# A change to a kernel

A Trainium2 kernel in Tile for eight cores. Each change is traced through the code before it is run; then its result is given, and at the end why.

## The inputs

From the reference program:

~~~python
D_MODEL = 2048
BATCH = 1
SEQ = 256
DEPTH = 1
CHUNK = 64
HEAD_DIM = 128
SWA_Q_HEADS = 8
SWA_KV_HEADS = 2
WINDOW = 128
WINDOW_CHUNKS = WINDOW // CHUNK
SB_HEADS = 8
SB_BLOCK = 128
DN_HEADS = 8
DN_CONV = 4
SWA_Q_W = SWA_Q_HEADS * HEAD_DIM
SWA_KV_W = SWA_KV_HEADS * HEAD_DIM
SB_W = SB_HEADS * HEAD_DIM
DN_W = DN_HEADS * HEAD_DIM
IN_WIDTHS = (SWA_Q_W, SWA_KV_W, SWA_KV_W,
             SB_W, SB_W, SB_W,
             3 * DN_W, DN_HEADS, DN_HEADS, DN_W,
             D_MODEL, D_MODEL, D_MODEL)
N_IN = sum(IN_WIDTHS)
N_GROUPS = 4
EXPERTS_PER_GROUP = 8
N_EXPERTS = N_GROUPS * EXPERTS_PER_GROUP
TOP_K = 2
D_EXPERT = 512
MOE_BLOCK = 128
PLE_DIM = 256
kernel_name = "hybrid_swa_stickbreak_gdn_hiermoe"
~~~

The reference program's inputs, by name, type and shape, before any split over the cores:

~~~text
x: bfloat16 [1, 256, 2048]
p: bfloat16 [1, 1, 256, 256]
mix_norm: bfloat16 [1, 2048]
w_in: bfloat16 [1, 2048, 14864]
swa_q_norm: bfloat16 [1, 128]
swa_k_norm: bfloat16 [1, 128]
swa_sinks: bfloat16 [1, 8]
sb_q_norm: bfloat16 [1, 128]
sb_k_norm: bfloat16 [1, 128]
dn_conv: bfloat16 [1, 4, 3072]
dn_a_log: bfloat16 [1, 8]
dn_dt_bias: bfloat16 [1, 8]
dn_out_norm: bfloat16 [1, 128]
w_branch_a: bfloat16 [1, 1024, 2048]
w_branch_b: bfloat16 [1, 1024, 2048]
w_branch_c: bfloat16 [1, 1024, 2048]
w_out: bfloat16 [1, 2048, 2048]
ffn_norm: bfloat16 [1, 2048]
w_group: bfloat16 [1, 2048, 4]
b_group: bfloat16 [1, 4]
w_router: bfloat16 [1, 2048, 32]
b_router: bfloat16 [1, 32]
w_e_gate: bfloat16 [1, 32, 2048, 512]
w_e_up: bfloat16 [1, 32, 2048, 512]
w_e_down: bfloat16 [1, 32, 512, 2048]
ple_norm: bfloat16 [1, 2048]
w_ple_gate: bfloat16 [1, 2048, 2048]
w_ple_proj: bfloat16 [1, 256, 2048]
~~~

## The kernel

This version passes the check below. Parts that the changes do not touch are left out, as marked.

~~~python
from contextlib import ExitStack
import numpy as np
import concourse.bass as bass
from concourse import mybir
A = mybir.AluOpType
F = mybir.ActivationFunctionType
AX = mybir.AxisListType
BF = mybir.dt.bfloat16
FH = mybir.dt.float16
FF = mybir.dt.float32
U32 = mybir.dt.uint32
ALL8 = ("core_a", "core_b", "hbm")
GROUPS = [list(range(8))]
NEG = -1.0e30
CAP = 64
RING = 13
WP2 = 4
DEBUG = False
O_AQ, O_AK, O_AV = 0, 1024, 1280
O_BQ, O_BK, O_BV = 1536, 2560, 3584
O_CQ, O_CK, O_CV = 4608, 5632, 6656
O_CA, O_CB, O_CZ = 7680, 7688, 7696
O_G = 8720
def input_shard_spec():
    return {
        "w_branch_a": (None, None, ALL8),
        "w_branch_b": (None, None, ALL8),
        "w_branch_c": (None, None, ALL8),
        "w_out": (None, None, ALL8),
        "w_ple_gate": (None, None, ALL8),
        "w_ple_proj": (None, None, ALL8),
        "w_e_gate": (None, ALL8, None, None),
# ... lines 33 to 47 left out
    for t, lo, n in ((0, 0, 128), (1, 128, 256)):
# ... lines 49 to 55 left out
class Sched:
    def __init__(self, filler):
        self.t, self.filler, self.done, self.live = 0.0, filler, set(), []
    def add(self, gen):
        self.live.append([0.0, None, gen])
    def fill(self):
        try:
            r = next(self.filler)
        except StopIteration:
            return False
        if isinstance(r, str):
            self.done.add(r)
        else:
            self.t += r
        return True
    def run(self):
        while self.live:
            for c in self.live:
                if c[0] <= self.t and (c[1] is None or c[1] in self.done):
                    c[1] = None
                    try:
                        r = next(c[2])
                    except StopIteration:
                        self.live.remove(c)
                        break
                    if isinstance(r, str):
                        c[1] = r
                    else:
                        self.t += r[0]
                        c[0] = self.t + r[1]
                    break
            else:
                if not self.fill():
                    w = [c[0] for c in self.live if c[1] is None or c[1] in self.done]
                    self.t = max(self.t, min(w))
def kernel(tc, ins, outs):
# ... lines 92 to 94 left out
    def dbg(name, ap, dt=FF):
        if not DEBUG:
            return
        shape = list(ap.shape)
        d = nc.dram_tensor("dbg_" + name, shape, dt)
        idx = tuple(slice(None) for _ in shape)
        nc.gpsimd.dma_start(d[idx], ap)
# ... lines 102 to 109 left out
    ):
# ... lines 111 to 113 left out
        def psum(name, shape=(128, 512), dt=FF):
            return pp.tile(list(shape), dt, name=name, tag="m")
        def psum_t(name, shape, dt):
            return pt.tile(list(shape), dt, name=name, tag="t")
        def psum_f(name, shape=(128, 256), dt=FF):
            return pf.tile(list(shape), dt, name=name, tag="f")
        def big(shape, dt, name):
            return bp.tile(list(shape), dt, name=name, tag="big")
        def k2(shape, name, dt=FF):
            return mp.tile(list(shape), dt, name=name, tag="k2", bufs=7)
        def k3(shape, name):
            return mp.tile(list(shape), FF, name=name, tag="k3", bufs=3)
# ... lines 126 to 128 left out
        cst = cp.tile([128, 1344], BF, name="cst")
        grow = cp.tile([16, 128], BF, name="grow")
        grow2 = cp.tile([17, 128], BF, name="grow2")
        sc_b = cp.tile([128, 3], BF, name="sc_b")
# ... lines 133 to 138 left out
        for k, nm in enumerate(("swa_q_norm", "swa_k_norm", "sb_q_norm", "sb_k_norm", "dn_out_norm")):
            (nc.scalar if k < 3 else nc.gpsimd).dma_start(grow2[k:1 + k, :], ins[nm][:, :])
        for k, nm in ((1, "dn_a_log"), (2, "dn_dt_bias"), (0, "swa_sinks")):
            nc.gpsimd.dma_start(sc_b[:, k:k + 1], ins[nm][0, bass.ds(pid, 1)].partition_broadcast(128))
        nc.gpsimd.dma_start(cst[:, 512:1344], cdram[:, 512:1344])
        xown = sp.tile([128, 2, 256], BF, name="xown")
# ... lines 145 to 149 left out
        ones = cp.tile([128, 128], FF, name="ones")
        nc.vector.memset(ones[:], 1.0)
        eps6 = cp.tile([128, 1], FF, name="eps6")
        nc.vector.memset(eps6[:], 1e-6)
        ones_b = cp.tile([128, 128], BF, name="ones_b")
        nc.gpsimd.memset(ones_b[:], 1.0)
        w_in = ins["w_in"]
        def wslice(dst, off):
            nc.sync.dma_start(dst, w_in[0, :, bass.ds(off, dst.shape[2])].rearrange("(c p) n -> p c n", p=128))
        def wtile(name, shape=(128, 16, 256)):
            return wp.tile(list(shape), BF, name=name, tag="w")
# ... lines 161 to 164 left out
        wab = cp.tile([128, 16, 16], BF, name="wab")
# ... lines 166 to 180 left out
        for grp in ("ab", "c"):
            w = wtile("w_br" + grp)
            for i, b in enumerate(grp):
                w_br[b] = w[:, 8 * i:8 * i + 8, :]
                nc.sync.dma_start(w_br[b], ins["w_branch_" + b][0].rearrange("(c p) n -> p c n", p=128))
        w_out = wtile("w_out")
        nc.sync.dma_start(w_out[:], ins["w_out"][0].rearrange("(c p) n -> p c n", p=128))
        moe_w = {}
        moe_list = []
        for e in range(4):
            for m, nm in (("g", "w_e_gate"), ("u", "w_e_up")):
                for h in range(2):
                    moe_list.append(((m, e, h), (128, 8, 512), ins[nm][0, e, h * 1024:(h + 1) * 1024, :]))
            for h in range(2):
                moe_list.append((("d", e, h), (128, 4, 1024), ins["w_e_down"][0, e, :, h * 1024:(h + 1) * 1024]))
        def moe_load(lo, hi, pool):
            for key, shape, src in moe_list[lo:hi]:
                w = pool.tile(list(shape), BF, name="we_%s%d%d" % key, tag="w")
                n = shape[1] // 4
                for i in range(4):
                    nc.sync.dma_start(w[:, i * n:(i + 1) * n, :], src.rearrange("(c p) n -> p c n", p=128)[:, i * n:(i + 1) * n, :])
                moe_w[key] = w
        E = mybir.EngineType
        order_guard = ExitStack()
        order_guard.enter_context(tc.manual_schedule(engines={E.PE, E.Activation, E.DVE}))
        ident = cp.tile([128, 128], FF, name="ident")
        upper = cp.tile([128, 128], FF, name="upper")
# ... lines 208 to 210 left out
        gcol = cp.tile([128, 16], FF, name="gcol")
        nc.vector.tensor_copy(gcol[:], gps[:])
        def rstd_of(dst, src, scale):
            nc.scalar.activation(dst, src, F.Ln, bias=eps6[:], scale=scale)
            nc.scalar.activation(dst, dst, F.Exp, scale=-0.5)
        xhi = big([128, 16, 256], FH, "xhi")
        xlo = big([128, 16, 256], FH, "xlo")
        junk = xlo[:].rearrange("p (a k) n -> p a (k n)", a=2).bitcast(BF)
        ssq = cp.tile([128, 2], FF, name="ssq")
# ... lines 220 to 232 left out
        rstd = cp.tile([128, 2], FF, name="rstd")
# ... lines 234 to 236 left out
        dg = mp.tile([128, 2, 128], FF, name="dg")
        for t in range(2):
            nc.vector.tensor_scalar(dg[:, t, :], ident[:], rstd[:, t:t + 1], None, A.mult)
        def mm4(ps, w, xx, k0, first, last):
            for k in range(k0, k0 + 4):
                nc.tensor.matmul(ps, lhsT=w[:, k, :], rhs=xx[:, k, :], start=(first and k == 0), stop=(last and k == 15))
        def proj(w, lo, evac, name="psj"):
            ps = psum_f(name)
            for h in range(2 if lo else 1):
                for k0 in range(0, 16, 4):
                    mm4(ps[:], w, (xhi, xlo)[h], k0, h == 0, h == (1 if lo else 0))
                    if k0 < 12 or h < lo:
                        yield 0.53
            evac(ps)
            yield 0.53
        def run_all(g):
            for _ in g:
                pass
        rB = mp.tile([128, 256], FF, name="rB")
# ... lines 256 to 259 left out
        gcol2 = cp.tile([128, 17], FF, name="gcol2")
        def conv(s):
            def ev(ps):
                nc.vector.tensor_mul(cpad[:, s, 3:259], ps[:], rB[:])
                cw = gcol2[:, 5 + 4 * s:9 + 4 * s]
                nc.scalar.activation(cy[:, s, :], cpad[:, s, 0:256], F.Copy, scale=cw[:, 0:1])
                for j in range(1, 4):
                    nc.vector.scalar_tensor_tensor(cy[:, s, :], cpad[:, s, j:j + 256], cw[:, j:j + 1], cy[:, s, :], A.mult, A.add)
                nc.scalar.activation(cs[:, s, :], cy[:, s, :], F.Silu)
            return ev
# ... lines 270 to 282 left out
        for t in range(2):
            for h, xx in enumerate((xhi, xlo)):
                for k in range(16):
                    nc.tensor.matmul(abps[:, t, :], lhsT=xx[:, k, t * 128:(t + 1) * 128], rhs=wab[:, k, :], start=(h == 0 and k == 0), stop=(h == 1 and k == 15))
        ab = cp.tile([128, 2, 2], FF, name="ab")
        for t in range(2):
            for h in range(2):
                nc.vector.tensor_scalar(ab[:, t, h:h + 1], abps[:, t, bass.ds(pid + 8 * h, 1)], rstd[:, t:t + 1], None, A.mult)
        nc.scalar.preload_act_table_set("natural_log_exp_and_others")
        gath = {}
        def gather(src, nm, dst):
            with tc.collective(replica_groups=GROUPS, shared_outs=[dst], sems=1) as cc:
                (recv,) = cc.sems
                inc = cc.remote_dma_broadcast_einops(dst, src, remote_sem=recv, repeat="R p f -> S p R f")
                cc.wait_inc(recv, inc, acquire=[dst])
        scf = cp.tile([128, 3], FF, name="scf")
        oc_t = mp.tile([128, 256], FF, name="oc")
        zg = mp.tile([128, 256], FF, name="zg")
        def gdn():
# ... lines 302 to 304 left out
            ea = cp.tile([128, 1], FF, name="ea")
            nc.scalar.activation(ea[:], scf[:, 1:2], F.Exp)
            av = cp.tile([128, 2], FF, name="av_")
            nc.vector.tensor_scalar(av[:], ab[:, :, 0], scf[:, 2:3], None, A.add)
            sp1 = cp.tile([128, 2], FF, name="sp1")
            nc.scalar.activation(sp1[:], av[:], F.Abs)
            nc.scalar.activation(sp1[:], sp1[:], F.Exp, scale=-1.0)
            nc.scalar.activation(sp1[:], sp1[:], F.Ln, bias=1.0)
            g = cp.tile([128, 2], FF, name="g")
            nc.vector.scalar_tensor_tensor(g[:], av[:], 0.0, sp1[:], A.max, A.add)
            nc.vector.tensor_scalar(g[:], g[:], ea[:], -1.0, A.mult, A.mult)
            beta = cp.tile([128, 2], FF, name="beta")
# ... lines 317 to 320 left out
            nbeta = cp.tile([128, 2], FF, name="nbeta")
            nc.vector.tensor_scalar_mul(nbeta[:], beta[:], -1.0)
            ug = mp.tile([128, 2, 128], FF, name="ug")
# ... lines 324 to 337 left out
            gc = cp.tile([128, 2], FF, name="gc")
            nc.vector.tensor_copy(gc[:], gp2[:, 256:258])
            ngc = cp.tile([128, 2], FF, name="ngc")
            nc.vector.tensor_scalar_mul(ngc[:], gc[:], -1.0)
            gcb = mp.tile([128, 2, 128], FF, name="gcb")
            nc.vector.tensor_copy(gcb[:].rearrange("p a b -> p (a b)"), gp2[:, 0:256])
            dT = mp.tile([128, 2, 128], FF, name="dT")
            dS = mp.tile([128, 2, 128], FF, name="dS")
# ... lines 346 to 353 left out
            P = k2([128, 2, 2, 128], "P")
# ... lines 355 to 360 left out
            TT = mp.tile([128, 2, 128], FF, name="TT", bufs=2)
# ... lines 362 to 364 left out
            for it in range(6):
# ... lines 366 to 374 left out
                if it == 0:
# ... lines 376 to 378 left out
                    egb = mp.tile([128, 128], FF, name="egb")
                    nc.scalar.activation(egb[:], gcb[:, 1, :], F.Exp)
                    kbs = cp.tile([128, 2], FF, name="kbs")
                    nc.scalar.activation(kbs[:], gc[:], F.Exp)
                    nc.vector.tensor_mul(kbs[:], kbs[:], nbeta[:])
                    kss = cp.tile([128, 1], FF, name="kss")
                    nc.vector.tensor_sub(kss[:], gcb[:, 0, 127:128], gc[:, 0:1])
                    nc.scalar.activation(kss[:], kss[:], F.Exp)
                elif it == 1:
# ... lines 388 to 391 left out
                    kb1 = mp.tile([128, 128], FF, name="kb1")
                    nc.vector.tensor_scalar(kb1[:], pkv[:, 1, :], kbs[:, 1:2], None, A.mult)
                    ks0 = mp.tile([128, 128], FF, name="ks0")
                    nc.scalar.activation(ks0[:], pkv[:, 0, :], F.Copy, scale=kss[:])
                    vb = mp.tile([128, 2, 128], FF, name="vb")
                    for n in range(2):
                        nc.scalar.activation(vb[:, n, :], pkv[:, 2 + n, :], F.Copy, scale=beta[:, n:n + 1])
                elif it == 2:
# ... lines 400 to 403 left out
                    aT = mp.tile([128, 2, 128], FF, name="aT")
                    nc.vector.tensor_mul(aT[:], qkps[:], dT[:])
                    qe = mp.tile([128, 128], FF, name="qe")
# ... lines 407 to 411 left out
                TTn = mp.tile([128, 2, 128], FF, name="TT", bufs=2)
                nc.vector.tensor_add(TTn[:], ps2[:], TT[:])
                P, TT = Pn, TTn
# ... lines 415 to 417 left out
            u0 = mp.tile([128, 128], FF, name="u0")
# ... lines 419 to 421 left out
            nw1 = mp.tile([128, 128], FF, name="nw1")
# ... lines 423 to 426 left out
            S1 = mp.tile([128, 128], FF, name="S1")
# ... lines 428 to 435 left out
            v1 = mp.tile([128, 128], FF, name="v1")
# ... lines 437 to 451 left out
        vv = mp.tile([128, 2, 256], FF, name="vv")
        sc = 128.0 ** -0.5
        def norm_qk(raw, gq, gk):
            sq = k2([128, 2, 256], "sq")
            nc.scalar.activation(sq[:], raw[:], F.Square)
            yield 0.0, 0.8
            ps = psum("psn", (128, 512))
            nc.tensor.matmul(ps[:], lhsT=ones[:], rhs=sq[:], start=True, stop=True)
            rs = k2([128, 2, 256], "rs")
            rstd_of(rs[:].rearrange("p a b -> p (a b)"), ps[:], 1.0 / 128)
            qk = k2([128, 2, 256], "qk")
            for s, gg in enumerate((gq, gk)):
                nc.vector.scalar_tensor_tensor(qk[:, s, :], raw[:, s, :], gcol2[:, gg:gg + 1], rs[:, s, :], A.mult, A.mult)
            yield 1.05, 2.1
            z = psum("zz", (128, 384))
            nc.tensor.matmul(z[:, 0:128], lhsT=qk[:, 0, 0:128], rhs=qk[:, 1, 0:128], start=True, stop=True)
            nc.tensor.matmul(z[:, 128:384], lhsT=qk[:, 0, 128:256], rhs=qk[:, 1, 0:256], start=True, stop=True)
            return z
        def attn_out(src, vcol, o):
            ps = psum_t("pT", [128, 3, 128], FF)
            for b in range(3):
                nc.tensor.transpose(ps[:, b, :], src[:, b * 128:(b + 1) * 128], ident[:])
            pT = mp.tile([128, 3, 128], FF, name="pT", bufs=2)
            nc.scalar.copy(pT[:], ps[:])
            yield 0.8, 0.6
            yield "v"
            ps = psum("po", (128, 256))
            vs = slice(vcol, vcol + 128)
            nc.tensor.matmul(ps[:, 0:128], lhsT=vv[:, 0, vs], rhs=pT[:, 0, :], start=True, stop=True)
            nc.tensor.matmul(ps[:, 128:256], lhsT=vv[:, 0, vs], rhs=pT[:, 1, :], start=True, stop=False)
            nc.tensor.matmul(ps[:, 128:256], lhsT=vv[:, 1, vs], rhs=pT[:, 2, :], start=False, stop=True)
            nc.scalar.copy(o, ps[:])
            yield 0.8, 0.0
        oh_ = {b: mp.tile([128, 256 if b != "c" else 512], FH, name="ohead_" + b) for b in "abc"}
        evab = big([128, 2, 8 * 256], FH, "evab")
        evs = {"b": evab[:, 0, :].rearrange("p (r f) -> p r f", r=8), "a": evab[:, 1, :].rearrange("p (r f) -> p r f", r=8)}
        def branch_b():
            yield "b"
            z = yield from norm_qk(raws["b"], 2, 3)
            zc = mp.tile([128, 384], FF, name="zc", tag="zt", bufs=3)
            nc.vector.scalar_tensor_tensor(zc[:], z[:], sc, mask_b, A.mult, A.add)
            zs = mp.tile([128, 384], FF, name="zs", tag="zt", bufs=3)
            nc.scalar.activation(zs[:], zc[:], F.Abs)
            nc.scalar.activation(zs[:], zs[:], F.Exp, scale=-1.0)
            nc.scalar.activation(zs[:], zs[:], F.Ln, bias=1.0)
            yield 0.8, 2.0
            nc.vector.scalar_tensor_tensor(zs[:], zc[:], 0.0, zs[:], A.max, A.add)
            zcum = mp.tile([128, 384], FF, name="zcum", tag="zt", bufs=3)
            rv = slice(127, None, -1)
            nc.vector.tensor_tensor_scan(zcum[:, rv], zs[:, rv], zs[:, rv], 0.0, A.add, A.max)
            yield 0.0, 0.6
            rv = slice(383, 127, -1)
            nc.vector.tensor_tensor_scan(zcum[:, rv], zs[:, rv], zs[:, rv], 0.0, A.add, A.max)
            yield 0.0, 0.6
            nc.vector.tensor_sub(zc[:], zc[:], zcum[:])
            nc.scalar.activation(zs[:], zc[:], F.Exp)
            yield 0.0, 1.2
            yield from attn_out(zs, 0, oh_["b"][:])
            gather(oh_["b"][:], "evb", evs["b"])
        def branch_a():
            yield "a"
            z = yield from norm_qk(raws["a"], 0, 1)
            zc = mp.tile([128, 384], FF, name="zca", tag="zt", bufs=3)
            nc.vector.scalar_tensor_tensor(zc[:], z[:], sc, mask_a, A.mult, A.add)
            mx = cp.tile([128, 2], FF, name="mx")
            nc.vector.reduce_max(mx[:, 0:1], zc[:, 0:128], axis=AX.X)
            nc.vector.reduce_max(mx[:, 1:2], zc[:, 128:384], axis=AX.X)
            nmx = cp.tile([128, 2], FF, name="nmx")
            nc.vector.tensor_scalar(nmx[:], mx[:], scf[:, 0:1], -1.0, A.max, A.mult)
            den = cp.tile([128, 2], FF, name="den")
            es = cp.tile([128, 2], FF, name="es")
            yield 0.8, 1.2
            for t, (lo, hi) in enumerate(((0, 128), (128, 384))):
                nc.scalar.activation(zc[:, lo:hi], zc[:, lo:hi], F.Exp, bias=nmx[:, t:t + 1], accum_out=den[:, t:t + 1])
                nc.scalar.activation(es[:, t:t + 1], scf[:, 0:1], F.Exp, bias=nmx[:, t:t + 1])
            yield 0.0, 1.0
            nc.vector.tensor_add(den[:], den[:], es[:])
            nc.vector.reciprocal(den[:], den[:])
            for t, (lo, hi) in enumerate(((0, 128), (128, 384))):
                nc.vector.tensor_scalar(zc[:, lo:hi], zc[:, lo:hi], den[:, t:t + 1], None, A.mult)
            yield 0.0, 0.8
            yield from attn_out(zc, 128, oh_["a"][:])
            gather(oh_["a"][:], "eva", evs["a"])
        raws, gates = {}, {}
        def filler():
            for nm, ww in (("b", ((0, w_bq), (1, w_bk))), ("a", ((1, w_ak), (0, w_aq)))):
                raws[nm] = raw = k2([128, 2, 256], "raw")
                for s, w in ww:
                    yield from proj(w, 1, lambda ps: nc.vector.tensor_mul(raw[:, s, :], ps[:], rB[:]))
                yield nm
                if nm == "b":
                    yield from own_x()
            for t in range(2):
                ps = psum_f("psv2")
                for i, w in enumerate((w_bv, w_av)):
                    for k in range(16):
                        nc.tensor.matmul(ps[:, i * 128:(i + 1) * 128], lhsT=xhi[:, k, t * 128:(t + 1) * 128], rhs=w[:, k, :], start=(k == 0), stop=(k == 15))
                        if k % 8 == 7 and (i, k) != (1, 15):
                            yield 0.53
                nc.scalar.activation(vv[:, t, :], ps[:], F.Copy, scale=rstd[:, t:t + 1])
                yield 0.53
            yield "v"
            yield from proj(w_cz, 1, lambda ps: nc.vector.tensor_mul(zg[:], ps[:], rB[:]))
            yield "z"
            for b in range(3):
                gates["abc"[b]] = gt = k2([128, 2, 256], "gate")
                for c in range(2):
                    yield from proj(w_g[b][:, :, c * 128:(c + 1) * 128], 0, lambda ps: nc.vector.tensor_mul(gt[:, c, :], ps[:], rB[:]))
        xoT = sp.tile([128, 2, 256], FF, name="xoT")
        def own_x():
            pso = psum_f("pso", [128, 2, 256], BF)
            for c in range(2):
                for t in range(2):
                    nc.tensor.transpose(pso[:, c, t * 128:(t + 1) * 128], xown[:, t, c * 128:(c + 1) * 128], ident_b)
            nc.scalar.copy(xoT[:], pso[:])
            yield 0.3
        S = Sched(filler())
        S.add(gdn())
        S.add(branch_b())
        S.add(branch_a())
        S.run()
        moe_load(0, 12, wp)
        bias_b = cp.tile([128, 36], BF, name="bias_b")
        nc.gpsimd.dma_start(bias_b[:, 0:32], ins["b_router"][0, :].partition_broadcast(128))
        nc.gpsimd.dma_start(bias_b[:, 32:36], ins["b_group"][0, :].partition_broadcast(128))
        me_dram = nc.inline_tensor(np.arange(32, dtype=np.float32).reshape(8, 4), name="me4")
        me4 = cp.tile([128, 4], FF, name="me4")
        nc.gpsimd.dma_start(me4[:], me_dram[bass.ds(pid, 1), :].squeeze(0).partition_broadcast(128))
        wr_b = sp.tile([128, 2, 36], BF, name="wr_b")
        nc.gpsimd.dma_start(wr_b[:, :, 0:32], ins["w_router"][0].rearrange("(c p) n -> p c n", p=128))
        nc.gpsimd.dma_start(wr_b[:, :, 32:36], ins["w_group"][0].rearrange("(c p) n -> p c n", p=128))
        gob = cp.tile([4, 128], BF, name="gob")
        for k, nm in enumerate(("ffn_norm", "ple_norm")):
            nc.gpsimd.dma_start(gob[2 * k:2 * k + 2, :], ins[nm][0, bass.ds(pid * 256, 256)].rearrange("(c p) -> c p", p=128))
        pj_b = sp.tile([128, 2, 256], BF, name="pj_b")
        nc.gpsimd.dma_start(pj_b[:], ins["w_ple_proj"][0].rearrange("(c p) n -> p c n", p=128))
        ptok = sp.tile([128, 2, 256], BF, name="ptok")
        nc.gpsimd.dma_start(ptok[:], ins["p"][0, 0].rearrange("(t p) n -> p t n", p=128))
        while S.fill():
            if "z" in S.done and "zdone" not in S.done:
                S.done.add("zdone")
                nc.scalar.preload_act_table_set("sigmoid_and_others")
                emit_c = True
# ... lines 595 to 597 left out
                nc.vector.tensor_mul(oc_t[:], oc_t[:], zg[:])
                och = oh_["c"]
                nc.scalar.copy(och[:, 0:256], oc_t[:])
                nc.vector.tensor_sub(och[:, 256:512], oc_t[:], och[:, 0:256])
                evc = big([128, 8, 512], FH, "evc")
                gather(och[:], "evc", evc[:])
        dbg("oa", oh_["a"][:], FH)
        dbg("ob", oh_["b"][:], FH)
        dbg("oc", oh_["c"][:, 0:256], FH)
        for b in "bac":
            nc.scalar.activation(gates[b][:], gates[b][:], F.Sigmoid)
        mrg = k2([128, 2, 256], "mrg")
        mrg_h = mp.tile([128, 2, 256], FH, name="mrg_h")
        for i, b in enumerate("bac"):
            ps = psum("psm", (128, 2, 256))
            for c in range(2):
                if b != "c":
                    rhs = [evs[b][:, k, :] for k in range(8)]
                else:
                    rhs = [evc[:, k, 0:256] for k in range(8)] + [evc[:, k, 256:512] for k in range(8)]
                for k, r in enumerate(rhs):
                    nc.tensor.matmul(ps[:, c, :], lhsT=w_br[b][:, k % 8, c * 128:(c + 1) * 128], rhs=r, start=(k == 0), stop=(k == len(rhs) - 1))
            if i == 0:
                nc.vector.tensor_mul(mrg[:], ps[:], gates[b][:])
            else:
                t2 = k2([128, 2, 256], "t2")
                nc.vector.tensor_mul(t2[:], ps[:], gates[b][:])
                nc.vector.tensor_add((mrg if i == 1 else mrg_h)[:], mrg[:], t2[:])
        nc.scalar.preload_act_table_set("natural_log_exp_and_others")
        dbg("mrg", mrg_h[:], FH)
        mg = big([128, 8, 512], FH, "mg")
        gather(mrg_h[:].rearrange("p a b -> p (a b)"), "mg", mg[:])
        mstack.close()
        mo = ostack.enter_context(tc.sbuf_pool(name="moe", bufs=1, reuse_waits="tile"))
        tp = ostack.enter_context(tc.sbuf_pool(name="tmp2", bufs=2, reuse_waits="tile"))
        wp2 = ostack.enter_context(tc.sbuf_pool(name="wring2", bufs=WP2, reuse_waits="tile"))
        moe_load(12, 12 + WP2, wp2)
        moe_load(12 + WP2, 24, wp)
        w_pg = wtile("w_pg")
        nc.sync.dma_start(w_pg[:], ins["w_ple_gate"][0].rearrange("(c p) n -> p c n", p=128))
        def warm(n):
            ps = psum_f("warm", (128, 512))
            for _ in range(n):
                nc.tensor.matmul(ps[:], lhsT=cst[:, 0:128], rhs=cst[:, 0:512], start=True, stop=True)
        gown = cp.tile([128, 4], FF, name="gown")
# ... lines 643 to 645 left out
        wrg = mo.tile([128, 2, 36], FF, name="wrg")
        for c in range(2):
            nc.vector.tensor_scalar(wrg[:, c, :], wr_b[:, c, :], gown[:, c:c + 1], None, A.mult)
        bias_f = cp.tile([128, 36], FF, name="bias_f")
        nc.vector.tensor_copy(bias_f[:], bias_b[:])
        LG = mo.tile([128, 2, 40], FF, name="LG")
        nc.vector.memset(LG[:], NEG)
        posm = mo.tile([128, 128], BF, name="posm")
        nc.vector.scalar_tensor_tensor(posm[:], ident_b, -257.0, upper_b, A.mult, A.add)
        iota_m = mo.tile([128, CAP], BF, name="iota_m")
        nc.vector.tensor_scalar_add(iota_m[:], iota, -256.0)
        warm(12)
        x1T = mo.tile([128, 2, 256], FF, name="x1T")
        x1sq = tp.tile([128, 2, 256], FF, name="x1sq", bufs=1)
        hg = tp.tile([128, 2, 256], BF, name="hg", bufs=1)
        for c in range(2):
            ps = psum("psx1", (128, 256))
            for k in range(16):
                nc.tensor.matmul(ps[:], lhsT=w_out[:, k, c * 128:(c + 1) * 128], rhs=mg[:, k // 2, (k % 2) * 256:(k % 2 + 1) * 256], start=(k == 0), stop=(k == 15))
            nc.vector.tensor_add(x1T[:, c, :], ps[:], xoT[:, c, :])
            nc.vector.tensor_scalar(hg[:, c, :], x1T[:, c, :], gown[:, c:c + 1], None, A.mult)
            nc.scalar.activation(x1sq[:, c, :], x1T[:, c, :], F.Square)
        dbg("x1T", x1T[:])
# ... lines 669 to 675 left out
        lp = mo.tile([128, 2, 37], FF, name="lp")
        nc.vector.tensor_copy(lp[:, :, 0:36], pl[:, :, 0:36])
        nc.vector.tensor_copy(lp[:, :, 36], pq[:])
        evl = mo.tile([128, 8, 74], FF, name="evl")
        gather(lp[:].rearrange("p a b -> p (a b)"), "evl", evl[:])
        ph = psum_t("ph", [128, 2, 256], BF)
        for c in range(2):
            for t in range(2):
                nc.tensor.transpose(ph[:, t, c * 128:(c + 1) * 128], hg[:, c, t * 128:(t + 1) * 128], ident_b)
        htok = tp.tile([128, 2, 256], BF, name="htok", bufs=1)
        nc.scalar.copy(htok[:], ph[:])
        evh = big([128, 8, 512], BF, "evh")
        gather(htok[:].rearrange("p a b -> p (a b)"), "evh", evh[:])
        pps = psum_t("pps", [128, 2, 256], BF)
        for c in range(2):
            for t in range(2):
                nc.tensor.transpose(pps[:, c, t * 128:(t + 1) * 128], ptok[:, t, c * 128:(c + 1) * 128], ident_b)
        pT = tp.tile([128, 2, 256], BF, name="pT_", bufs=1)
        nc.scalar.copy(pT[:], pps[:])
        pp_s = mo.tile([128, 2, 256], FF, name="pp_s")
        ps = psum("pspp", (128, 2, 256))
# ... lines 697 to 700 left out
        x1p = mo.tile([128, 2, 256], FF, name="x1p")
        for c in range(2):
            nc.vector.tensor_scalar(x1p[:, c, :], x1T[:, c, :], gown[:, 2 + c:3 + c], None, A.mult)
        L = mo.tile([128, 2, 37], FF, name="L")
        nc.vector.reduce_sum(L[:].rearrange("p a b -> p (a b)"), evl[:].rearrange("p r f -> p f r"), axis=AX.X)
        r2 = cp.tile([128, 2], FF, name="r2")
        rstd_of(r2[:], L[:, :, 36], 1.0 / 2048)
        for t in range(2):
            nc.vector.scalar_tensor_tensor(LG[:, t, 0:36], L[:, t, 0:36], r2[:, t:t + 1], bias_f[:], A.mult, A.add)
        gm = mo.tile([128, 2, 8], FF, name="gm")
        gi = mo.tile([128, 2, 8], U32, name="gi")
        em = mo.tile([128, 2, 8], FF, name="em")
        ei = mo.tile([128, 2, 8], U32, name="ei")
        ML = mo.tile([128, 2, 32], FF, name="ML")
# ... lines 715 to 718 left out
        nh = mo.tile([128, 2, 4], FF, name="nh")
        nc.vector.tensor_tensor(nh[:], iota[:, 0:4].unsqueeze(1).broadcast_to([128, 2, 4]), gi[:, :, 0:1].broadcast_to([128, 2, 4]), A.not_equal)
        for t in range(2):
            nc.vector.scalar_tensor_tensor(ML[:, t, :].rearrange("p (g e) -> p g e", e=8), nh[:, t, :].unsqueeze(2).broadcast_to([128, 4, 8]), NEG, LG[:, t, 0:32].rearrange("p (g e) -> p g e", e=8), A.mult, A.add)
# ... lines 723 to 726 left out
        Ej = mo.tile([128, 2, 2, 4], FF, name="Ej")
        for t in range(2):
            nc.vector.tensor_tensor(Ej[:, t], me4[:].unsqueeze(1).broadcast_to([128, 2, 4]), ei[:, t, 0:2].unsqueeze(2).broadcast_to([128, 2, 4]), A.is_equal)
        Mb = mo.tile([128, 2, 4], BF, name="Mb")
        nc.vector.tensor_add(Mb[:], Ej[:, :, 0, :], Ej[:, :, 1, :])
# ... lines 732 to 734 left out
        nc.tensor.matmul(ppos[:, 1, :], lhsT=posm[:], rhs=Mb[:, 1, :], start=False, stop=True)
        Dp = mo.tile([128, 8, CAP], BF, name="Dp")
        nc.vector.tensor_tensor(Dp[:], iota_m[:].unsqueeze(1).broadcast_to([128, 8, CAP]), ppos[:].rearrange("p t e -> p (t e)").unsqueeze(2).broadcast_to([128, 8, CAP]), A.is_equal)
        for t in range(2):
            nc.scalar.activation(evh[:, :, t * 256:(t + 1) * 256], evh[:, :, t * 256:(t + 1) * 256], F.Copy, scale=r2[:, t:t + 1])
        xs = big([128, 16, 4 * CAP], BF, "xs")
        for c in range(0, 16, 2):
            ps = psum("pxs", (128, 2, 4 * CAP))
            for d in range(2):
                for t in range(2):
                    lo = t * 256 + d * 128
                    nc.tensor.matmul(ps[:, d, :], lhsT=evh[:, c // 2, lo:lo + 128], rhs=Dp[:, t * 4:t * 4 + 4, :].rearrange("p e s -> p (e s)"), start=(t == 0), stop=(t == 1))
            if c % 4:
                nc.vector.tensor_copy(xs[:, c:c + 2, :], ps[:])
            else:
                nc.scalar.copy(xs[:, c:c + 2, :], ps[:])
        gex = mo.tile([128, 2, 4], FF, name="gex")
        ngm = cp.tile([128, 2], FF, name="ngm")
        nc.vector.tensor_scalar_mul(ngm[:], gm[:, :, 0], -1.0)
        gsum = cp.tile([128, 2], FF, name="gsum")
        for t in range(2):
            nc.scalar.activation(gex[:, t, :], LG[:, t, 32:36], F.Exp, bias=ngm[:, t:t + 1], accum_out=gsum[:, t:t + 1])
        w12 = cp.tile([128, 2, 2], FF, name="w12")
        w2 = cp.tile([128, 2], FF, name="w2")
# ... lines 759 to 761 left out
        w1 = cp.tile([128, 2], FF, name="w1")
# ... lines 763 to 767 left out
        Wt = mo.tile([128, 2, 4], FF, name="Wt")
        nc.vector.tensor_add(Wt[:], Ej[:, :, 0, :], Ej[:, :, 1, :])
        Cw = tp.tile([128, 8, CAP], BF, name="Cw", bufs=1)
        nc.vector.tensor_tensor(Cw[:], Dp[:], Wt[:].rearrange("p t e -> p (t e)").unsqueeze(2).broadcast_to([128, 8, CAP]), A.mult)
        ysl = big([128, 2, 2048], FH, "ysl")
        cT = mo.tile([128, 2, 256], BF, name="cT")
        for pr in range(2):
            hids = []
            for q in range(2):
# ... lines 777 to 788 left out
                sg = tp.tile([128, 4, CAP], FF, name="sg")
                nc.scalar.activation(sg[:], psg[:, 0], F.Silu)
                hid = tp.tile([128, 4, CAP], BF, name="hid")
                nc.vector.tensor_mul(hid[:], sg[:], psg[:, 1])
                hids.append(hid)
            for db in range(4):
                ps = psum("psd", (128, 512))
# ... lines 796 to 803 left out
        nc.scalar.preload_act_table_set("natural_log_exp_and_others")
        yT = big([128, 2, 16, 128], BF, "yT")
        yr = mo.tile([128, 2, 2, 128], BF, name="yr")
        for t in range(2):
            for c in range(0, 16, 4):
                ps = psum("psy", (128, 4, 128))
                for d in range(4):
                    for pr in range(2):
                        nc.tensor.matmul(ps[:, d, :], lhsT=ysl[:, pr, (c + d) * 128:(c + d + 1) * 128], rhs=cT[:, pr, t * 128:(t + 1) * 128], start=(pr == 0), stop=(pr == 1))
                if c % 8:
                    nc.vector.tensor_copy(yT[:, t, c:c + 4, :], ps[:])
                else:
                    nc.scalar.copy(yT[:, t, c:c + 4, :], ps[:])
            ysrc = yT[:, t].rearrange("p c t -> p (c t)")
            ydst = yr[:, t].rearrange("p c t -> p (c t)")
            with tc.collective(replica_groups=GROUPS, shared_outs=[ydst], shared_ins=[ysrc], sems=1) as cc:
                (recv,) = cc.sems
                inc = cc.remote_dma_broadcast_einops(ydst, ysrc, remote_sem=recv, reduce="R p (S f) -> S p f", op=A.add)
                cc.wait_inc(recv, inc, acquire=[ydst], acquire_for_writing=[ysrc])
        post = big([128, 4, 512], FF, "post")
        x2T = post[:, 0].rearrange("p (c t) -> p c t", c=2)
        x2sq = post[:, 1].rearrange("p (c t) -> p c t", c=2)
        x2t = post[:, 2].rearrange("p (t n) -> p t n", t=2)
        pg = post[:, 3].rearrange("p (t n) -> p t n", t=2)
        pay = mo.tile([128, 2, 256], BF, name="pay")
        sq3 = mo.tile([128, 2], FF, name="sq3")
        evs3 = mo.tile([128, 2, 8], FF, name="evs3")
        evp = big([128, 2, 8, 256], BF, "evp")
        evo = big([128, 2, 8, 256], BF, "evo")
        ob_ = mo.tile([128, 2, 256], BF, name="outb")
        s3 = cp.tile([128, 2], FF, name="s3")
        r3 = cp.tile([128, 2], FF, name="r3")
        for t in range(2):
            sl = slice(t * 128, (t + 1) * 128)
            for c in range(2):
                nc.vector.scalar_tensor_tensor(pay[:, t, c * 128:(c + 1) * 128], yr[:, t, c, :], gown[:, 2 + c:3 + c], x1p[:, c, sl], A.mult, A.add)
            gather(pay[:, t, :], "evp", evp[:, t])
            nc.vector.tensor_add(x2T[:, :, sl], x1T[:, :, sl], yr[:, t])
            nc.scalar.activation(x2sq[:, :, sl], x2T[:, :, sl], F.Square)
            psq = psum("psq", (128, 1))
# ... lines 844 to 846 left out
            for c in range(2):
                nc.tensor.matmul(psq[:], lhsT=x2sq[:, c, sl], rhs=ones[:, 0:1], start=(c == 0), stop=(c == 1))
            nc.vector.tensor_copy(sq3[:, t:t + 1], psq[:])
            gather(sq3[:, t:t + 1], "evs3", evs3[:, t, :].unsqueeze(2))
            nc.scalar.copy(x2t[:, t, :], px2[:])
        dbg("x2T", x2T)
        for t in range(2):
            nc.vector.reduce_sum(s3[:, t:t + 1], evs3[:, t, :], axis=AX.X)
            rstd_of(r3[:, t:t + 1], s3[:, t:t + 1], 1.0 / 2048)
            ps = psum("pspg", (128, 256))
            for k in range(16):
                nc.tensor.matmul(ps[:], lhsT=evp[:, t, k // 2, (k % 2) * 128:(k % 2 + 1) * 128], rhs=w_pg[:, k, :], start=(k == 0), stop=(k == 15))
            if t == 0:
                nr3 = cp.tile([128, 1], FF, name="nr3")
                nc.vector.tensor_scalar_mul(nr3[:], r3[:, 0:1], -1.0)
                nc.vector.tensor_scalar(pg[:, t, :], ps[:], nr3[:], 80.0, A.mult, A.min)
                nc.scalar.activation(pg[:, t, :], pg[:, t, :], F.Exp)
                nc.vector.tensor_scalar_add(pg[:, t, :], pg[:, t, :], 1.0)
                nc.vector.reciprocal(pg[:, t, :], pg[:, t, :])
            else:
                nc.scalar.preload_act_table_set("sigmoid_and_others")
                nc.scalar.activation(pg[:, t, :], ps[:], F.Sigmoid, scale=r3[:, t:t + 1])
            nc.vector.tensor_mul(pg[:, t, :], pg[:, t, :], pp_s[:, t, :])
            nc.vector.tensor_add(ob_[:, t, :], pg[:, t, :], x2t[:, t, :])
            gather(ob_[:, t, :], "evo", evo[:, t])
            nc.sync.dma_start(out[0, t * 128:(t + 1) * 128, :].rearrange("p (r c) -> p r c", r=8), evo[:, t])
        if DEBUG: print("POOL", [p.current_size()/131072 for p in (cp, mo, tp, wp2)])
        order_guard.close()
        ostack.close()
~~~

## The check

Each version is built for the chip and then run in the instruction-level simulator with its race detector on. The run must end, and the outputs must be finite and agree with the reference within bounds. A version can fail by a data race, a semaphore race, a deadlock, NaN or inf, wrong values, a read of memory that it has not written, or a refusal by the build. The simulator fills memory that was never written with NaN and refuses most reads of bytes that still belong to an earlier tile. Tile gives a tile its slot at its first write; tiles of one tag take their slots in the order in which the code first writes them, while other ready work may be reordered; a deadlock over slots is found when the kernel is built.

## Change 1, to the kernel above

~~~diff
--- before.py
+++ after.py
@@ -15,6 +15,9 @@
 CAP = 64
 RING = 13
 WP2 = 4
+DEPTH = 4
+WARM1 = 18
+WARM2 = 16
 DEBUG = False
 O_AQ, O_AK, O_AV = 0, 1024, 1280
 O_BQ, O_BK, O_BV = 1536, 2560, 3584
@@ -193,12 +196,20 @@
                     moe_list.append(((m, e, h), (128, 8, 512), ins[nm][0, e, h * 1024:(h + 1) * 1024, :]))
             for h in range(2):
                 moe_list.append((("d", e, h), (128, 4, 1024), ins["w_e_down"][0, e, :, h * 1024:(h + 1) * 1024]))
-        def moe_load(lo, hi, pool):
+        moe_dmas = []
+        def sync_dep(inst, to):
+            tc.add_manual_dep(inst.ins, to.ins.name, mybir.DependencyInfo(mybir.DependencyClass.Sync, mybir.DependencyReason.DATA), reason="dma pacing")
+        def moe_load(lo, hi, pool, after=None):
             for key, shape, src in moe_list[lo:hi]:
                 w = pool.tile(list(shape), BF, name="we_%s%d%d" % key, tag="w")
                 n = shape[1] // 4
                 for i in range(4):
-                    nc.sync.dma_start(w[:, i * n:(i + 1) * n, :], src.rearrange("(c p) n -> p c n", p=128)[:, i * n:(i + 1) * n, :])
+                    d = nc.sync.dma_start(w[:, i * n:(i + 1) * n, :], src.rearrange("(c p) n -> p c n", p=128)[:, i * n:(i + 1) * n, :])
+                    if after is not None:
+                        sync_dep(d, after)
+                    if len(moe_dmas) >= DEPTH:
+                        sync_dep(d, moe_dmas[-DEPTH])
+                    moe_dmas.append(d)
                 moe_w[key] = w
         E = mybir.EngineType
         order_guard = ExitStack()
@@ -289,12 +300,11 @@
             for h in range(2):
                 nc.vector.tensor_scalar(ab[:, t, h:h + 1], abps[:, t, bass.ds(pid + 8 * h, 1)], rstd[:, t:t + 1], None, A.mult)
         nc.scalar.preload_act_table_set("natural_log_exp_and_others")
-        gath = {}
-        def gather(src, nm, dst):
-            with tc.collective(replica_groups=GROUPS, shared_outs=[dst], sems=1) as cc:
-                (recv,) = cc.sems
-                inc = cc.remote_dma_broadcast_einops(dst, src, remote_sem=recv, repeat="R p f -> S p R f")
-                cc.wait_inc(recv, inc, acquire=[dst])
+        def coll(outs_, n, ins_=()):
+            return tc.collective(replica_groups=GROUPS, shared_outs=outs_, shared_ins=list(ins_), sems=n)
+        def send(cc, i, src, dst):
+            inc = cc.remote_dma_broadcast_einops(dst, src, remote_sem=cc.sems[i], repeat="R p f -> S p R f")
+            return lambda: cc.wait_inc(cc.sems[i], inc, acquire=[dst])
         scf = cp.tile([128, 3], FF, name="scf")
         oc_t = mp.tile([128, 256], FF, name="oc")
         zg = mp.tile([128, 256], FF, name="zg")
@@ -507,7 +517,7 @@
             nc.scalar.activation(zs[:], zc[:], F.Exp)
             yield 0.0, 1.2
             yield from attn_out(zs, 0, oh_["b"][:])
-            gather(oh_["b"][:], "evb", evs["b"])
+            arrive["b"] = send(cc1, 0, oh_["b"][:], evs["b"])
         def branch_a():
             yield "a"
             z = yield from norm_qk(raws["a"], 0, 1)
@@ -531,7 +541,7 @@
                 nc.vector.tensor_scalar(zc[:, lo:hi], zc[:, lo:hi], den[:, t:t + 1], None, A.mult)
             yield 0.0, 0.8
             yield from attn_out(zc, 128, oh_["a"][:])
-            gather(oh_["a"][:], "eva", evs["a"])
+            arrive["a"] = send(cc1, 1, oh_["a"][:], evs["a"])
         raws, gates = {}, {}
         def filler():
             for nm, ww in (("b", ((0, w_bq), (1, w_bk))), ("a", ((1, w_ak), (0, w_aq)))):
@@ -565,12 +575,16 @@
                     nc.tensor.transpose(pso[:, c, t * 128:(t + 1) * 128], xown[:, t, c * 128:(c + 1) * 128], ident_b)
             nc.scalar.copy(xoT[:], pso[:])
             yield 0.3
+        evc = big([128, 8, 512], FH, "evc")
+        arrive = {}
+        c1stack = ExitStack()
+        cc1 = c1stack.enter_context(coll([evs["b"], evs["a"], evc[:]], 3))
         S = Sched(filler())
         S.add(gdn())
         S.add(branch_b())
         S.add(branch_a())
         S.run()
-        moe_load(0, 12, wp)
+        moe_load(0, 10, wp)
         bias_b = cp.tile([128, 36], BF, name="bias_b")
         nc.gpsimd.dma_start(bias_b[:, 0:32], ins["b_router"][0, :].partition_broadcast(128))
         nc.gpsimd.dma_start(bias_b[:, 32:36], ins["b_group"][0, :].partition_broadcast(128))
@@ -599,8 +613,7 @@
                 och = oh_["c"]
                 nc.scalar.copy(och[:, 0:256], oc_t[:])
                 nc.vector.tensor_sub(och[:, 256:512], oc_t[:], och[:, 0:256])
-                evc = big([128, 8, 512], FH, "evc")
-                gather(och[:], "evc", evc[:])
+                arrive["c"] = send(cc1, 2, och[:], evc[:])
         dbg("oa", oh_["a"][:], FH)
         dbg("ob", oh_["b"][:], FH)
         dbg("oc", oh_["c"][:, 0:256], FH)
@@ -609,6 +622,9 @@
         mrg = k2([128, 2, 256], "mrg")
         mrg_h = mp.tile([128, 2, 256], FH, name="mrg_h")
         for i, b in enumerate("bac"):
+            arrive[b]()
+            if b == "c":
+                c1stack.close()
             ps = psum("psm", (128, 2, 256))
             for c in range(2):
                 if b != "c":
@@ -626,15 +642,15 @@
         nc.scalar.preload_act_table_set("natural_log_exp_and_others")
         dbg("mrg", mrg_h[:], FH)
         mg = big([128, 8, 512], FH, "mg")
-        gather(mrg_h[:].rearrange("p a b -> p (a b)"), "mg", mg[:])
+        evh = big([128, 8, 512], BF, "evh")
+        evl = sp.tile([128, 8, 74], FF, name="evl")
+        c2stack = ExitStack()
+        cc2 = c2stack.enter_context(coll([mg[:], evl[:], evh[:]], 3))
+        mg_in = send(cc2, 0, mrg_h[:].rearrange("p a b -> p (a b)"), mg[:])
         mstack.close()
         mo = ostack.enter_context(tc.sbuf_pool(name="moe", bufs=1, reuse_waits="tile"))
         tp = ostack.enter_context(tc.sbuf_pool(name="tmp2", bufs=2, reuse_waits="tile"))
         wp2 = ostack.enter_context(tc.sbuf_pool(name="wring2", bufs=WP2, reuse_waits="tile"))
-        moe_load(12, 12 + WP2, wp2)
-        moe_load(12 + WP2, 24, wp)
-        w_pg = wtile("w_pg")
-        nc.sync.dma_start(w_pg[:], ins["w_ple_gate"][0].rearrange("(c p) n -> p c n", p=128))
         def warm(n):
             ps = psum_f("warm", (128, 512))
             for _ in range(n):
@@ -654,14 +670,17 @@
         nc.vector.scalar_tensor_tensor(posm[:], ident_b, -257.0, upper_b, A.mult, A.add)
         iota_m = mo.tile([128, CAP], BF, name="iota_m")
         nc.vector.tensor_scalar_add(iota_m[:], iota, -256.0)
-        warm(12)
+        warm(WARM1)
+        mg_in()
         x1T = mo.tile([128, 2, 256], FF, name="x1T")
         x1sq = tp.tile([128, 2, 256], FF, name="x1sq", bufs=1)
         hg = tp.tile([128, 2, 256], BF, name="hg", bufs=1)
         for c in range(2):
             ps = psum("psx1", (128, 256))
             for k in range(16):
-                nc.tensor.matmul(ps[:], lhsT=w_out[:, k, c * 128:(c + 1) * 128], rhs=mg[:, k // 2, (k % 2) * 256:(k % 2 + 1) * 256], start=(k == 0), stop=(k == 15))
+                mm = nc.tensor.matmul(ps[:], lhsT=w_out[:, k, c * 128:(c + 1) * 128], rhs=mg[:, k // 2, (k % 2) * 256:(k % 2 + 1) * 256], start=(k == 0), stop=(k == 15))
+                if c == 0 and k == 0:
+                    moe_load(10, 12, wp, after=mm)
             nc.vector.tensor_add(x1T[:, c, :], ps[:], xoT[:, c, :])
             nc.vector.tensor_scalar(hg[:, c, :], x1T[:, c, :], gown[:, c:c + 1], None, A.mult)
             nc.scalar.activation(x1sq[:, c, :], x1T[:, c, :], F.Square)
@@ -676,16 +695,14 @@
         lp = mo.tile([128, 2, 37], FF, name="lp")
         nc.vector.tensor_copy(lp[:, :, 0:36], pl[:, :, 0:36])
         nc.vector.tensor_copy(lp[:, :, 36], pq[:])
-        evl = mo.tile([128, 8, 74], FF, name="evl")
-        gather(lp[:].rearrange("p a b -> p (a b)"), "evl", evl[:])
+        evl_in = send(cc2, 1, lp[:].rearrange("p a b -> p (a b)"), evl[:])
         ph = psum_t("ph", [128, 2, 256], BF)
         for c in range(2):
             for t in range(2):
                 nc.tensor.transpose(ph[:, t, c * 128:(c + 1) * 128], hg[:, c, t * 128:(t + 1) * 128], ident_b)
         htok = tp.tile([128, 2, 256], BF, name="htok", bufs=1)
         nc.scalar.copy(htok[:], ph[:])
-        evh = big([128, 8, 512], BF, "evh")
-        gather(htok[:].rearrange("p a b -> p (a b)"), "evh", evh[:])
+        evh_in = send(cc2, 2, htok[:].rearrange("p a b -> p (a b)"), evh[:])
         pps = psum_t("pps", [128, 2, 256], BF)
         for c in range(2):
             for t in range(2):
@@ -702,7 +719,13 @@
         for c in range(2):
             nc.vector.tensor_scalar(x1p[:, c, :], x1T[:, c, :], gown[:, 2 + c:3 + c], None, A.mult)
         L = mo.tile([128, 2, 37], FF, name="L")
-        nc.vector.reduce_sum(L[:].rearrange("p a b -> p (a b)"), evl[:].rearrange("p r f -> p f r"), axis=AX.X)
+        warm(WARM2)
+        evl_in()
+        red = nc.vector.reduce_sum(L[:].rearrange("p a b -> p (a b)"), evl[:].rearrange("p r f -> p f r"), axis=AX.X)
+        moe_load(12, 12 + WP2, wp2, after=red)
+        moe_load(12 + WP2, 24, wp)
+        w_pg = wtile("w_pg")
+        nc.sync.dma_start(w_pg[:], ins["w_ple_gate"][0].rearrange("(c p) n -> p c n", p=128))
         r2 = cp.tile([128, 2], FF, name="r2")
         rstd_of(r2[:], L[:, :, 36], 1.0 / 2048)
         for t in range(2):
@@ -735,15 +758,17 @@
         nc.tensor.matmul(ppos[:, 1, :], lhsT=posm[:], rhs=Mb[:, 1, :], start=False, stop=True)
         Dp = mo.tile([128, 8, CAP], BF, name="Dp")
         nc.vector.tensor_tensor(Dp[:], iota_m[:].unsqueeze(1).broadcast_to([128, 8, CAP]), ppos[:].rearrange("p t e -> p (t e)").unsqueeze(2).broadcast_to([128, 8, CAP]), A.is_equal)
-        for t in range(2):
-            nc.scalar.activation(evh[:, :, t * 256:(t + 1) * 256], evh[:, :, t * 256:(t + 1) * 256], F.Copy, scale=r2[:, t:t + 1])
+        Dr = mo.tile([128, 2, 4 * CAP], FH, name="Dr")
+        nc.vector.tensor_tensor(Dr[:], Dp[:].rearrange("p (t e) s -> p t (e s)", t=2), r2[:].unsqueeze(2).broadcast_to([128, 2, 4 * CAP]), A.mult)
+        evh_in()
+        c2stack.close()
         xs = big([128, 16, 4 * CAP], BF, "xs")
         for c in range(0, 16, 2):
             ps = psum("pxs", (128, 2, 4 * CAP))
             for d in range(2):
                 for t in range(2):
                     lo = t * 256 + d * 128
-                    nc.tensor.matmul(ps[:, d, :], lhsT=evh[:, c // 2, lo:lo + 128], rhs=Dp[:, t * 4:t * 4 + 4, :].rearrange("p e s -> p (e s)"), start=(t == 0), stop=(t == 1))
+                    nc.tensor.matmul(ps[:, d, :], lhsT=evh[:, c // 2, lo:lo + 128], rhs=Dr[:, t, :], start=(t == 0), stop=(t == 1))
             if c % 4:
                 nc.vector.tensor_copy(xs[:, c:c + 2, :], ps[:])
             else:
@@ -804,6 +829,15 @@
         nc.scalar.preload_act_table_set("natural_log_exp_and_others")
         yT = big([128, 2, 16, 128], BF, "yT")
         yr = mo.tile([128, 2, 2, 128], BF, name="yr")
+        evs3 = mo.tile([128, 2, 8], FF, name="evs3")
+        evp = wp.tile([128, 2, 8, 256], BF, name="evp", tag="w")
+        evo = wp.tile([128, 2, 8, 256], BF, name="evo", tag="w")
+        ysrc = [yT[:, t].rearrange("p c t -> p (c t)") for t in range(2)]
+        ydst = [yr[:, t].rearrange("p c t -> p (c t)") for t in range(2)]
+        sdst = [evs3[:, t, :].unsqueeze(2) for t in range(2)]
+        c3stack = ExitStack()
+        cc3 = c3stack.enter_context(coll(ydst + [evp[:, 0], evp[:, 1]] + sdst + [evo[:, 0], evo[:, 1]], 8, ysrc))
+        rs_in = []
         for t in range(2):
             for c in range(0, 16, 4):
                 ps = psum("psy", (128, 4, 128))
@@ -814,12 +848,7 @@
                     nc.vector.tensor_copy(yT[:, t, c:c + 4, :], ps[:])
                 else:
                     nc.scalar.copy(yT[:, t, c:c + 4, :], ps[:])
-            ysrc = yT[:, t].rearrange("p c t -> p (c t)")
-            ydst = yr[:, t].rearrange("p c t -> p (c t)")
-            with tc.collective(replica_groups=GROUPS, shared_outs=[ydst], shared_ins=[ysrc], sems=1) as cc:
-                (recv,) = cc.sems
-                inc = cc.remote_dma_broadcast_einops(ydst, ysrc, remote_sem=recv, reduce="R p (S f) -> S p f", op=A.add)
-                cc.wait_inc(recv, inc, acquire=[ydst], acquire_for_writing=[ysrc])
+            rs_in.append(cc3.remote_dma_broadcast_einops(ydst[t], ysrc[t], remote_sem=cc3.sems[t], reduce="R p (S f) -> S p f", op=A.add))
         post = big([128, 4, 512], FF, "post")
         x2T = post[:, 0].rearrange("p (c t) -> p c t", c=2)
         x2sq = post[:, 1].rearrange("p (c t) -> p c t", c=2)
@@ -827,17 +856,16 @@
         pg = post[:, 3].rearrange("p (t n) -> p t n", t=2)
         pay = mo.tile([128, 2, 256], BF, name="pay")
         sq3 = mo.tile([128, 2], FF, name="sq3")
-        evs3 = mo.tile([128, 2, 8], FF, name="evs3")
-        evp = big([128, 2, 8, 256], BF, "evp")
-        evo = big([128, 2, 8, 256], BF, "evo")
+        pay_in, sq_in, evo_in = [], [], []
         ob_ = mo.tile([128, 2, 256], BF, name="outb")
         s3 = cp.tile([128, 2], FF, name="s3")
         r3 = cp.tile([128, 2], FF, name="r3")
         for t in range(2):
             sl = slice(t * 128, (t + 1) * 128)
+            cc3.wait_inc(cc3.sems[t], rs_in[t], acquire=[ydst[t]], acquire_for_writing=[ysrc[t]])
             for c in range(2):
                 nc.vector.scalar_tensor_tensor(pay[:, t, c * 128:(c + 1) * 128], yr[:, t, c, :], gown[:, 2 + c:3 + c], x1p[:, c, sl], A.mult, A.add)
-            gather(pay[:, t, :], "evp", evp[:, t])
+            pay_in.append(send(cc3, 2 + t, pay[:, t, :], evp[:, t]))
             nc.vector.tensor_add(x2T[:, :, sl], x1T[:, :, sl], yr[:, t])
             nc.scalar.activation(x2sq[:, :, sl], x2T[:, :, sl], F.Square)
             psq = psum("psq", (128, 1))
@@ -847,12 +875,14 @@
             for c in range(2):
                 nc.tensor.matmul(psq[:], lhsT=x2sq[:, c, sl], rhs=ones[:, 0:1], start=(c == 0), stop=(c == 1))
             nc.vector.tensor_copy(sq3[:, t:t + 1], psq[:])
-            gather(sq3[:, t:t + 1], "evs3", evs3[:, t, :].unsqueeze(2))
+            sq_in.append(send(cc3, 4 + t, sq3[:, t:t + 1], sdst[t]))
             nc.scalar.copy(x2t[:, t, :], px2[:])
         dbg("x2T", x2T)
         for t in range(2):
+            sq_in[t]()
             nc.vector.reduce_sum(s3[:, t:t + 1], evs3[:, t, :], axis=AX.X)
             rstd_of(r3[:, t:t + 1], s3[:, t:t + 1], 1.0 / 2048)
+            pay_in[t]()
             ps = psum("pspg", (128, 256))
             for k in range(16):
                 nc.tensor.matmul(ps[:], lhsT=evp[:, t, k // 2, (k % 2) * 128:(k % 2 + 1) * 128], rhs=w_pg[:, k, :], start=(k == 0), stop=(k == 15))
@@ -868,8 +898,11 @@
                 nc.scalar.activation(pg[:, t, :], ps[:], F.Sigmoid, scale=r3[:, t:t + 1])
             nc.vector.tensor_mul(pg[:, t, :], pg[:, t, :], pp_s[:, t, :])
             nc.vector.tensor_add(ob_[:, t, :], pg[:, t, :], x2t[:, t, :])
-            gather(ob_[:, t, :], "evo", evo[:, t])
+            evo_in.append(send(cc3, 6 + t, ob_[:, t, :], evo[:, t]))
+        for t in range(2):
+            evo_in[t]()
             nc.sync.dma_start(out[0, t * 128:(t + 1) * 128, :].rearrange("p (r c) -> p r c", r=8), evo[:, t])
+        c3stack.close()
         if DEBUG: print("POOL", [p.current_size()/131072 for p in (cp, mo, tp, wp2)])
         order_guard.close()
         ostack.close()
~~~

### Trace

1. Hunks, in order.
 - Constants: `DEPTH`, `WARM1`, `WARM2`.
 - `moe_load`: paces its DMAs by manual Sync edges, tag "w".
 - `gather` is removed; `coll` and `send` split opening, sending and waiting.
 - Branches b, a, c: sends on `cc1.sems[0..2]`; `evc` (tag "big") is opened before `S.run()`.
 - `moe_load(0, 10, wp)` replaces (0, 12).
 - Merge loop: `arrive[b]()`, and `c1stack.close()` at "c".
 - `cc2`: `mg`, `evl` (now in `sp`), `evh`, three semaphores.
 - Expert loads 10–11 follow the first x1 matmul; loads 12–23 and `w_pg` follow `red`.
 - `Dr` [128, 2, 256] FH replaces the in-place scaling of `evh`.
 - `cc3`: eight semaphores over `yr`, `evp`, `evs3`, `evo`, with `ysrc` as `shared_ins`; `evp` and `evo` go to tag "w".
 - Tail: the waits move down to their consumers.

2. Names. Does `arrive` exist when a branch runs? `arrive = {}` and `cc1 = ...` stand before `S.run()`, and the generators run only there. `arrive["c"]` is set in the fill loop, ahead of the merge. `DEPTH = 4` shares a name with a reference constant, but the printed kernel reads it only in `moe_load`.

3. Pacing. With four DMAs per tile, the fifth DMA (index 4) takes an edge to index 0, a middle one (index 40, tile 10) to index 36, and the last (95) to 91. The edges go back in trace order. Tile 10 also has an edge to `mm`, the x1 matmul with c=0, k=0. Does `mm` need tile 10? It reads `w_out` and `mg` only. `moe_load(12, 12 + WP2, wp2, after=red)` hangs on `evl`, which needs no expert weight. No cycle appears.

4. Slots of tag "w", taking 13 from `RING`. `w_brab`, `w_brc` and `w_out` hold three, leaving ten for tiles 0–9. Tiles 10 and 11 can take the two branch weights' slots after the merge. Tiles 16–23 and `w_pg` need nine more, from `w_out` and spent experts; the readers of those do not wait for the later tiles. `evp` and `evo` come next, after the FFN. Each is 2·8·256·2 = 8192 bytes, the same as [128,16,256] bf16. The ring closes.

5. Tag "big". Its count of buffers is left out. `evc` is now requested while `xhi` and `xlo` are in use. Could that block? If its slot is that of `xlo`, the collective's opening waits for the projections on PE, and PE first waits for `cc1` data at `arrive["b"]()`, after all of those. `mg` and `evh` are opened after the merge's matmuls have been emitted, so the slots of `evab` and `evc` come free without `cc2`.

6. `cc1` semaphores. One index per branch: 0, 1 and 2. Each has one increment count and one wait, `cc.wait_inc(cc.sems[i], inc, acquire=[dst])`. For b, a, c the wait precedes that branch's matmuls. Separate semaphores mean no wait can be met by another send. In `cc3` indices 0–7 are likewise disjoint: 0,1 reduce; 2,3 `pay`; 4,5 `sq3`; 6,7 `ob_`.

7. Source lifetime. `mrg_h` is still being sent when `mstack.close()` runs, and `mo` may overlay it. The old wait acquired only `dst` too, so it never said that the local send had finished. The send names `src` as a tracked access, and `reuse_waits="tile"` makes the new pools wait on tile releases. The printed lines give no unordered overwrite.

8. `Dr`. `Dp` viewed as [128, 2, 256], times `r2` broadcast to [128, 2, 256], is a VectorE multiply with SBUF operands, written before the `pxs` matmuls. The rhs `Dr[:, t, :]` has 256 columns; `ps[:, d, :]` for d=0,1 fills 2·256·4 = 2048 bytes, one bank. `r2` scales each token, a contraction row, so moving it from `evh` to `Dr` keeps the product. The bf16 lhsT with fp16 rhs reverses the pairing of `ysl` and `cT`. Values are sound.

9. `evl` and `evh`. `evl_in()` precedes `reduce_sum`; `evh_in()` precedes the `pxs` matmuls, and `c2stack.close()` comes after all three waits. `evl` adds 8·74·4 = 2368 bytes to `sp`, while `mo` loses 2368 and gains 1024 for `Dr`. The pool totals cannot be formed.

10. `cc3`. Previously each t ran in the order: four copies into `yT[:, t]`, then `with tc.collective(... shared_outs=[ydst], shared_ins=[ysrc], sems=1)`. So the sharing began after the bytes of that half existed. Now `coll(ydst + [...], 8, ysrc)` opens with both halves as `shared_ins` before `for t in range(2)`. The first writer of `yT` is `nc.scalar.copy(yT[:, t, c:c + 4, :], ps[:])`, inside the open collective.

11. Does anything else order a peer's read after that copy? The reduction is `reduce="R p (S f) -> S p f"`: destination S needs slice S of every core's source. The wait carries `acquire_for_writing=[ysrc[t]]`, so the source is taken back for writing only once increments have arrived. That reading fits peers that read `ysrc` during the collective. Under it, the opening handshake was what told a peer that the source was filled.

12. First trip by hand, t=0. The collective opens; core 0 finishes c=0,4,8,12 of `yT[:, 0]` and issues its reduce. Core 1 may still be at c=8. Core 0's own copies are ordered with its own DMA by Tile; core 1's copy of c=8..11 is ordered only with core 1's DMA. The wait on `cc3.sems[0]` comes after the transfer and cannot order its start. At t=1 the same holds for `yT[:, 1]`. Could the operation instead push from the owner? Then local tracking would close it, but `shared_ins` and the writing acquire would have little purpose. The collective's inside is not printed, and the Trainium skill does not say.

13. Tail. `evs3[:, t, :]` is waited for by `sq_in[t]()` before its reduce, `evp[:, t]` by `pay_in[t]()` before `pspg`, and `evo[:, t]` by `evo_in[t]()` before the output DMA. All eight waits come before `c3stack.close()`.

14. Weighing. Pacing, slots, semaphores, `Dr` and the split waits for the gathers close. What remains is that `yT` is shared as a source before its writes and filled while shared. With a peer-side read nothing orders it with the other core's copies, so an unordered access to `yT` is the forecast. The same spot could instead show as an unwritten read or as a builder refusal. It closes only if the reduce is sent by the owner or signals readiness at the call, so the verdict is not certain.

Verdict before the run: it fails with a data race (chance of passing: 36 in 100).

### Result

The version failed with a data race.

~~~text
concourse.bass_interp.WorkerRaceCondition: Worker process crashed during simulation: 1 (exit code 1), 2 (exit code 1), 3 (exit code 1), 5 (exit code 1), 6 (exit code 1), 7 (exit code 1), 8 (exit code 1)
Worker 1 raised bass_rust.RaceCondition: Multi-core race on yT_2234: prior op issued by core 0, current op issued by core 3 (detected on core 0)
READ(yT_2234) without proper synchronization with prior op WRITE(yT_2234) which is core 0 DVE instruction #178, but this READ is only synchronized with core 0 DVE instructions through #171.
Prior Instruction I-2260 : DVE TensorCopy wait:S[PE_88]>=1375 out=[dt.bfloat16@yT_2234_set+512:[[4096, 128], [1, 512]]] in=[dt.float32@psy_2251_set:[[512, 128], [1, 512]]]  update:S[DVE_88]++1 layer=timed_kernel
Current Instruction I-2281 :  PL RemoteDMABroadcastHostgenTriggerAnt wait:S[monotonic_255]>=R[Pool_monotonic_255_cnt] out=[dt.bfloat16@yr_2235_set:[[512, 128], [1, 256]]] in=[dt.bfloat16@yT_2234_set:[[4096, 128], [1, 2048]]] contiguous_bytes=512 remote_sem=107 remote_sem_name=collective_6_88 local_sem_update=SyncUpdate(sync_type='semaphore', id=130, ant_name='DMAHOSTGEN1_88', update_mode='sem-add-imm', update_value=16, update_reg=None) src_stride_d=512 src_stride_i=262144 src_stride_j=0 dst_stride_s=0 dst_stride_i=262144 dst_stride_j=0 dim_i=128 dim_j=1 dst_shared=False cce=1 cce_dtype=6 repli [cut]
Prior Instruction Traceback:
File "kernel.py", line 848, in kernel
nc.vector.tensor_copy(yT[:, t, c:c + 4, :], ps[:])
Current Instruction Traceback:
File "kernel.py", line 851, in kernel
rs_in.append(cc3.remote_dma_broadcast_einops(ydst[t], ysrc[t], remote_sem=cc3.sems[t], reduce="R p (S f) -> S p f", op=A.add))
~~~

## Trying a fix

Steps 10 to 12 found it: core 3's reduce I-2281 READs core 0's `yT_2234`, synchronized through DVE #171, while the half-0 `tensor_copy` I-2260 is #178. `cc3` opens too early; its opening must follow both fills. One later opening keeps eight semaphores without nesting. Other sends are pushes.

~~~diff
--- before.py
+++ after.py
@@ -836,7 +836,4 @@
         ydst = [yr[:, t].rearrange("p c t -> p (c t)") for t in range(2)]
         sdst = [evs3[:, t, :].unsqueeze(2) for t in range(2)]
-        c3stack = ExitStack()
-        cc3 = c3stack.enter_context(coll(ydst + [evp[:, 0], evp[:, 1]] + sdst + [evo[:, 0], evo[:, 1]], 8, ysrc))
-        rs_in = []
         for t in range(2):
             for c in range(0, 16, 4):
@@ -849,4 +846,8 @@
                 else:
                     nc.scalar.copy(yT[:, t, c:c + 4, :], ps[:])
+        c3stack = ExitStack()
+        cc3 = c3stack.enter_context(coll(ydst + [evp[:, 0], evp[:, 1]] + sdst + [evo[:, 0], evo[:, 1]], 8, ysrc))
+        rs_in = []
+        for t in range(2):
             rs_in.append(cc3.remote_dma_broadcast_einops(ydst[t], ysrc[t], remote_sem=cc3.sems[t], reduce="R p (S f) -> S p f", op=A.add))
         post = big([128, 4, 512], FF, "post")
~~~

Every core now announces `ysrc` only after all its `yT` copies, so both reduces on every peer follow all eight copies. Tiles, tags, semaphore indices and counts stay as they were; the first writes of tag "big" keep their order. The half-0 reduce no longer overlaps the half-1 matmuls. The main risk is a fault in the tail that the race hid, such as the shared use of `evp`, `evs3` and `evo` in one collective. Chance of passing: 86 in 100.

The patched version passed the check.

The run confirms that opening `cc3` after the fills removes the race and that no other fault shows in the check; the patched version was not run on a chip. The patch cures the fault and keeps the eight semaphores, but the half-0 reduce can no longer overlap the half-1 matmuls. The cause says the opening "must follow both fills"; that holds only because one opening names both halves and nothing later signals readiness to the peers. The kernel before the change shows another place: one opening per half, after that half's four copies, does not hold the half-0 reduce behind the half-1 copies.

## Why change 1 failed

The rule is that opening a collective publishes its `shared_ins`, and a `reduce=` broadcast pulls from them, so peers that wait for no later signal of readiness are ordered only with writes made before the opening. It rests on the message and on how the broadcast works: with `reduce=` each receiver reads its slice from all eight cores' sources. Before the change, each half's collective opened after that half's four copies.

On silicon a core that runs ahead could pull old bytes from a slower peer (inferred from the missing order, not run).

The trace in hindsight. The forecast of failure was right. Steps 10 to 12 decided it, and their ordering argument holds.

Step 5 is loose: `arrive["b"]()` only declares a count and holds no engine, so PE waits at the first matmul that reads `evs["b"]`; its conclusion stands. The counts hold: 96 load DMAs with the last edge from 95 to 91, 8192 bytes each for `evp` and `evo`, 2048 bytes per `pxs` bank, 2368 and 1024 bytes.

Step 12 left open whether the owner pushes; the message settles it as a pull by a peer. Step 14's alternatives, an unwritten read or a builder refusal, did not come first. Step 7's tracking of `src` was assumed, and steps 4, 5 and 9 rested in part on left-out pool sizes or lines; the patched version passed with those parts unchanged. The printed message concerns only the t=0 half, and the later opening orders both halves.

To carry over. When a collective's opening moves earlier, merged with others or alone, check for each `reduce=` broadcast, where nothing later signals readiness to the peers, that every core's writes to its source come before the opening that publishes it, because peers pull from it.
